# A change to a kernel

A Trainium2 kernel in Tile. Each change is traced through the code before it is run; then its result is given, and at the end why.

## The inputs

From the reference program:

~~~python
D_MODEL = 1024
BATCH = 1
SEQ = 256
DEPTH = 2
GRID_W = 64
CTX_LEN = 256
EPS = 1e-6
N_BRANCH = 3
M_HEADS = 4
M_DH = 128
M_WIDTH = M_HEADS * M_DH
M_CHUNK = 128
M_CONV = 3
M_FGATE_BIAS_LO = 3.0
M_FGATE_BIAS_HI = 6.0
A_HEADS = 8
A_NOPE = 64
A_ROPE = 32
A_VDIM = 64
A_QRANK = 384
A_KVRANK = 256
A_WIDTH = A_HEADS * A_VDIM
ATT_SCALE = (A_NOPE + A_ROPE) ** -0.5
Q_BLOCK = 128
ROPE_THETA = 10000.0
G_GROUPS = 4
G_CHUNK = 128
G_WIDTH = 512
G_DG = G_WIDTH // G_GROUPS
N_GROUPS = 4
EXP_PER_GROUP = 4
N_EXPERTS = N_GROUPS * EXP_PER_GROUP
TOP_K = 2
D_EXPERT = 512
IN_SPLIT = (M_WIDTH, M_WIDTH, M_WIDTH, M_WIDTH, 4 * M_HEADS, A_QRANK, A_KVRANK, A_ROPE,
            G_WIDTH, G_WIDTH, D_MODEL, D_MODEL, D_MODEL)
D_IN = sum(IN_SPLIT)
kernel_name = 'hybrid_mlstm_mla_gmlp_hmoe_diffusion_block'
~~~

The reference program's inputs, by name, type and shape:

~~~text
x: float32 [1, 256, 1024]
c: float32 [1, 1024]
ctx: float32 [1, 256, 1024]
c_ctx: float32 [1024]
w_ada: float32 [2, 1024, 6144]
b_ada: float32 [2, 6144]
norm1: float32 [2, 1024]
norm2: float32 [2, 1024]
final_norm: float32 [1024]
w_in: float32 [2, 1024, 6832]
m_conv: float32 [2, 3, 1024]
m_gate_b: float32 [2, 16]
m_norm: float32 [2, 512]
a_qnorm: float32 [2, 384]
a_wuq: float32 [2, 384, 768]
a_kvnorm: float32 [2, 256]
a_wukv: float32 [2, 256, 1024]
g_ws: float32 [2, 4, 128, 128]
g_bs: float32 [2, 4, 128]
g_vnorm: float32 [2, 512]
w_pa: float32 [2, 512, 1024]
w_pb: float32 [2, 512, 1024]
w_pc: float32 [2, 512, 1024]
w_out: float32 [2, 1024, 1024]
r_group: float32 [2, 1024, 4]
r_group_b: float32 [2, 4]
r_expert: float32 [2, 1024, 16]
r_expert_b: float32 [2, 16]
e_w1: float32 [2, 16, 1024, 512]
e_w3: float32 [2, 16, 1024, 512]
e_w2: float32 [2, 16, 512, 1024]
~~~

## The kernel

This version passes the check below. Parts that the changes do not touch are left out, as marked.

~~~python
from contextlib import ExitStack
import numpy as np
import concourse.bass as bass
import concourse.tile as tile
from concourse import mybir
from concourse.bass import ds
from concourse.masks import make_identity
from concourse._compat import with_exitstack
F32 = mybir.dt.float32
F32R = mybir.dt.float32r
BF16 = mybir.dt.bfloat16
I32 = mybir.dt.int32
AF = mybir.ActivationFunctionType
ALU = mybir.AluOpType
AX = mybir.AxisListType
PSUM = bass.MemoryType.PSUM
DRAM = bass.MemoryType.DRAM
P = 128
D = 1024
KT = 8
TC = 256
T = 512
EPS = 1e-6
NE = 16
DE = 512
NH = 4
AH = 8
ASC = 96 ** -0.5
BIG = float(2 ** 20)
SEGS = ((0, 0, TC), (1, TC, T))
C_BADA, C_N1, C_N2, C_CONV, C_QN, C_KVN, C_MN, C_GVN, C_MGB, C_FN, NVEC = 0, 48, 56, 64, 88, 91, 93, 97, 101, 102, 110
O_MQ, O_MK, O_MV, O_MO, O_MG, O_AQ, O_AKV, O_AKR, O_GU, O_GV, O_BRA, O_BRB, O_BRC = (
    0, 512, 1024, 1536, 2048, 2064, 2448, 2704, 2736, 3248, 3760, 4784, 5808)
PRE0 = 19
HMIX = 3
LATER = 1000
POOL0 = (4,5,7,10)
GAT = (2, 1)
OUT = (3, 4)
AHEAD0 = 8
LATE = 2
WHO0 = "00010011"
WHO1 = "00100000"
POST0 = 19
PRE1 = 16
POST1 = 22
FIRST0 = ['b2']*4+['a']+['h']*4+['a']*2+['wa']*2+['w']*2+['h']*4+['b2']*4+['e2']*2+['t2']*4
RING0 = ['w']*2+['b2']*4+['wa']*2+['h']*8
FIRST1 = ["x"]+["h","h","h","h","w","wa","a","a","a","ah"]+["t2"]*2
RING1 = ["h","h","h","h","w","wa","a","a","a","ah"]
TURN = 8
READY0 = 4
FIXED = 2
WIDE = 10
ORDER = ((0,), (1,), (10, 11), (2,), (3,), (12, 13), (4,), (5,), (14, 15), (6,), (7,), (8,), (9,))
EARLY1 = ((0, 1), (14, 15), (16, 17), (), (), (), ())
WHO = ("01010101", "0101")
TAGS = dict(ad=2, a=9, w=2, wa=2, wh=2, wl=2, h=8, t2=4, e1=2, e2=2, cz=2, b2=6)
SMALL = dict(r8=2, rt=2, gkr=1, mx=4, ars=4, ge=2, dn=2, oh=9, A=2, eq=2, eqm=2, tb=2, sw1=2, frs=2)
class Ctx:
    def t(self, shape, dt, tag, name=None):
        return self.sb.tile(shape, dt, name=name or tag, tag=tag, bufs=TAGS[tag])
    def s(self, shape, dt, tag, name=None):
        return self.sp.tile(shape, dt, name=name or tag, tag=tag, bufs=SMALL.get(tag, 1))
    def mm(self):
        return self.pm.tile([P, 512], F32, name="mm", tag="mm")
    def bank(self, shape, name):
        return self.ps.tile(shape, F32, name=name, tag="sm")
def preload(g, after, func):
    with g.tc.issue_after(after.ins):
        g.nc.scalar.preload_act_table(func)
def mm3(nc, ps, lh, ll, rh, rl, first, last):
    nc.tensor.matmul(ps, lh, rh, start=first, stop=False)
    nc.tensor.matmul(ps, lh, rl, start=False, stop=False)
    return nc.tensor.matmul(ps, ll, rh, start=False, stop=last)
ROWS = dict(a=4, b2=1, cz=1, t2=1, e2=1)
def unit_rows(tag):
    return ROWS.get(tag, 2)
def split_from(g, hi, lo, src, eng=None):
    g.nc.scalar.activation(hi, src, AF.Copy)
    (eng or g.nc.vector).tensor_tensor(lo, src, hi.bitcast(F32), op=ALU.subtract)
class Pipe:
    def __init__(self, g, tags, look, hl_tags):
        self.g, self.tags, self.look, self.hl_tags = g, tags, look, hl_tags
        self.units, self.items, self.raws, self.ready = [], [], {}, []
        self.single, self.half, self.loaded = False, None, 0
        self.pos = self.hl_i = self.pool = self.ahead = 0
    def add(self, key, parts, kt, nk, kind=""):
        tag = self.tags(len(self.units))
        nk = min(unit_rows(tag), nk)
        u = len(self.units)
        self.units.append((tag, parts, kt, nk))
        step = 2 if kind != "raw" else nk
        for o in range(0, nk, step):
            self.items.append((key, kt + o, min(step, nk - o), u, o, kind))
        return nk
    def add_matrix(self, key, parts, K, kind=""):
        kt = 0
        while kt < K:
            kt += self.add(key, parts, kt, K - kt, kind)
    def load(self, n):
        while self.loaded < min(n, len(self.units)):
            self.load_unit(self.loaded)
            self.loaded += 1
    def load_unit(self, u):
# ... lines 106 to 110 left out
        if tag == "x":
# ... lines 112 to 116 left out
            return
        if tag == "ah":
            if self.half is None:
                self.half = g.t([P, 2, 2, 512], F32, "a", "wraw")
# ... lines 121 to 131 left out
    def fill(self, n):
        g = self.g
        while len(self.ready) < min(n, len(self.items)):
# ... lines 135 to 143 left out
            else:
                hi, lo = g.t([P, 2, 512], F32R, "wh", "whi"), g.t([P, 2, 512], F32R, "wl", "wlo")
            self.hl_i += 1
            if kind == "kv":
# ... lines 148 to 157 left out
    def peek(self):
        return self.items[self.pos][0]
    def next(self, key):
        self.fill(self.pos + 1 + self.look)
        k, kt, nk = self.items[self.pos][0:3]
        assert k == key, (k, key)
        r = self.ready[self.pos]
        self.ready[self.pos] = None
        self.pos += 1
        return kt, nk, r
    def matrix(self, key, K):
        kt = 0
        while kt < K:
            k0, nk, r = self.next(key)
            assert k0 == kt
            yield kt, nk, r
            kt += nk
            if self.g.ticking:
                tick(self.g)
            early(self.g)
def sweep(nk, n, last):
    return [(kk, c) for c in range(n) for kk in range(nk)] if last else [(kk, c) for kk in range(nk) for c in range(n)]
def fm_group(g, key, K, nch, rhs, ncols, evac):
    ps = [g.mm() for _ in range(nch)]
    for kt, nk, (hi, lo) in g.pipe.matrix(key, K):
        for kk, c in sweep(nk, nch, kt + nk == K):
            k = kt + kk
            rh, rl = rhs(k, c)
            cs = slice(c * P, (c + 1) * P)
            mm3(g.nc, ps[c][:, 0:ncols[c]], hi[:, kk, cs], lo[:, kk, cs], rh, rl, k == 0, k == K - 1)
    for c in range(nch):
        evac(c, ps[c][:, 0:ncols[c]])
def tm_group(g, key, K, tiles, lhs, evac):
    ps = [g.mm() for _ in tiles]
    for kt, nk, (hi, lo) in g.pipe.matrix(key, K):
        for kk, i in sweep(nk, len(tiles), kt + nk == K):
            k = kt + kk
            lh, ll = lhs(k, tiles[i])
            mm3(g.nc, ps[i], lh, ll, hi[:, kk, :], lo[:, kk, :], k == 0, k == K - 1)
    for i, t in enumerate(tiles):
        evac(t, ps[i])
def ada_load(g, l, col, w, k0, nk, tag):
    per = {"a": 8, "wa": 4, "h": 4}[tag] * 256 // w
    res = []
    for k in range(k0, k0 + nk, per):
        raw = g.t([P, per, w], F32, tag, "adw")
        g.nc.sync.dma_start(raw, g.w_ada[l][k * P:(k + per) * P, col:col + w].rearrange("(k p) f -> p k f", p=P))
        res += [raw[:, i, :] for i in range(per)]
    return res
class Ada:
    def __init__(self, g, l, pieces, w=512):
        self.g, self.l, self.pieces, self.w = g, l, pieces, w
        self.k = 0
    def left(self):
        return 2 * len(self.pieces) - self.k // 4
    def load(self, tag, ahead=0):
        k = self.k + 4 * ahead
        return ada_load(self.g, self.l, self.pieces[k // KT] * self.w, self.w, k % KT, 4, tag)
    def step(self, raws=None, hold=False):
        g = self.g
        nc, l, n, w = g.nc, self.l, len(self.pieces), self.w
        if raws is None:
            raws = self.load("wa")
        if self.k == 0:
            self.ps = g.bank([P, w], "adps")
        for raw in raws:
# ... lines 224 to 230 left out
    def finish(self):
        g = self.g
        nc, l, n, w = g.nc, self.l, len(self.pieces), self.w
        nch = w // P
        ev = g.t([P, 512], F32, "t2", "ev")[:, 0:w]
        nc.scalar.activation(ev, self.ps, AF.Copy)
        po = g.bank([P, nch, 32], "adpo")
        for c in range(nch):
            nc.tensor.matmul(po[:, c, 0:2 * n], ev[:, c * P:(c + 1) * P], g.lsel[:, 0:2 * n], start=True, stop=True)
        i = 0
        while i < n:
            m = i
            while m + 1 < n and self.pieces[m + 1] == self.pieces[m] + 1:
                m += 1
            a, b = nch * self.pieces[i], nch * (self.pieces[m] + 1)
            nc.vector.tensor_tensor(g.ada[l][:, a:b, :].rearrange("p (j c) s -> p c j s", c=nch),
                                    po[:, :, 2 * i:2 * m + 2].rearrange("p c (j s) -> p c j s", s=2),
                                    g.vec[l][:, C_BADA + a:C_BADA + b].rearrange("p (j c) -> p c j", c=nch)[:, :, :, None].to_broadcast([P, nch, m + 1 - i, 2]),
                                    op=ALU.add)
            i = m + 1
class Rows:
    def __init__(self, g, chunks):
        self.g, self.chunks = g, list(chunks)
        self.raws, self.k = [], 0
    def left(self):
        return len(self.chunks) - self.k
    def load(self, n):
        g = self.g
        while len(self.raws) < min(n, len(self.chunks)):
            l, j, _ = self.chunks[len(self.raws)]
            raw = g.t([P, D], F32, "ad", "adw")
            r = (j - 16 if l == 0 else 32 + j) * P
            g.nc.sync.dma_start(raw, g.w_adt[r:r + P, :])
            self.raws.append(raw)
    def step(self):
        g = self.g
        self.load(self.k + 2)
        l, j, conds = self.chunks[self.k]
        raw = self.raws[self.k]
        for s in conds:
            out = raw if s == conds[-1] else g.t([P, D], BF16, "t2", "prod")
            with g.tc.high_priority(offset=-LATER):
                g.nc.vector.tensor_tensor_reduce(out=out, in0=raw, in1=g.cbc[:, s, :], scale=1.0,
                                                 scalar=g.vec[l][:, C_BADA + j:C_BADA + j + 1], op0=ALU.mult, op1=ALU.add,
                                                 accum_out=g.ada[l][:, j, s:s + 1])
        self.raws[self.k] = None
        self.k += 1
def tick(g, n=1):
    for _ in range(n):
        if g.rows.left():
            g.rows.step()
def early(g):
    if g.first:
        g.first.pop(0)()
def norm_sums(g, xcols, width, dve_busy=False, ss=None):
    nc = g.nc
    n = len(xcols)
    ss = g.bank([P, 512], "ss") if ss is None else ss
    for i in range(n):
        sq = g.t([P, 512], F32, "t2", "sq")
        if i % 2 == 0 or dve_busy:
            nc.scalar.activation(sq[:, 0:width], xcols[i], AF.Square)
        else:
            nc.vector.tensor_tensor(sq[:, 0:width], xcols[i], xcols[i], op=ALU.mult)
        r = 32 * (i % 4)
        nc.tensor.matmul(ss[r:r + 32, 0:width], g.ones[:, 0:32], sq[:, 0:width], start=(i < 4), stop=(i + 4 >= n))
    return ss
def token_rstd(g, ss, ng, nt, dim, pt):
    nc = g.nc
    sp = g.t([P, 512], F32, "t2", "sp")
    nc.vector.tensor_copy(sp[0:32 * ng, 0:nt * P], ss[0:32 * ng, 0:nt * P])
    for i in range(nt):
        nc.tensor.matmul(pt[:, i:i + 1], sp[0:32 * ng, i * P:(i + 1) * P], g.lsel[0:32 * ng, 0:1], start=True, stop=True)
    rs = g.s([P, 4], F32, "nrs")
    g.last = nc.scalar.activation(rs[:, 0:nt], pt[:, 0:nt], AF.Sqrt, scale=1.0 / dim, bias=g.eps)
    nc.vector.reciprocal(rs[:, 0:nt], rs[:, 0:nt])
    return rs
def norm_rstd(g, xcols, width, dim, ss=None, between=None):
    nc = g.nc
    nt = width // P
    ss = ss or norm_sums(g, xcols, width)
    rs = token_rstd(g, ss, min(len(xcols), 4), nt, dim, g.bank([P, 4], "sst"))
    if between:
        between()
    rr = g.bank([P, 512], "rr")
    for i in range(nt):
        nc.tensor.matmul(rr[:, i * P:(i + 1) * P], rs[:, i:i + 1].to_broadcast([P, P]), g.ident, start=True, stop=True)
    return rr
def modulation(g, l, which, A):
    nc = g.nc
    sh, sc, nv = (0, 8, C_N1) if which == 1 else (24, 32, C_N2)
    def scale(k, n):
        nc.vector.scalar_tensor_tensor(A[:, k:k + n, :], g.ada[l][:, sc + k:sc + k + n, :], 1.0,
                                       g.vec[l][:, nv + k:nv + k + n, None].to_broadcast([P, n, 2]), op0=ALU.add, op1=ALU.mult)
    return A, lambda k, s: g.ada[l][:, sh + k, s:s + 1], scale
def norm_mixer(g, l, between=None, then=None):
    nc = g.nc
# ... lines 328 to 330 left out
    g.ss = None
    A, B, scale = modulation(g, l, 1, g.s([P, KT, 2], F32, "A"))
    def chunk(k):
        if k % 2 == 0:
            scale(k, 2)
        u = g.t([P, 512], F32, "t2", "u")
        if l and k % HMIX:
            nc.vector.tensor_tensor(u, g.xT[:, k, :], rr, op=ALU.mult)
            for s, a, b in SEGS:
                nc.scalar.activation(u[:, a:b], u[:, a:b], AF.Identity, scale=A[:, k, s:s + 1], bias=B(k, s))
            split_from(g, g.h[k][:, 0, :], g.h[k][:, 1, :], u)
            return
# ... lines 343 to 348 left out
def h_cols(g, k, a, b):
    return g.h[k][:, 0, a:b], g.h[k][:, 1, a:b]
R_LO, R_HI = slice(64, 96), slice(96, 128)
def rotate(g, dst, src):
    nc = g.nc
    t1 = g.s([P, 256], F32, "rt")
    nc.vector.tensor_tensor(t1[R_LO, :], src[R_LO, :], g.rope[R_LO, 0, :], op=ALU.mult)
    t2 = g.s([P, 256], F32, "rt")
    nc.vector.tensor_tensor(t2[R_LO, :], src[R_HI, :], g.rope[R_HI, 1, :], op=ALU.mult)
    nc.vector.tensor_tensor(dst, t1[R_LO, :], t2[R_LO, :], op=ALU.add)
def attention_proj(g, l):
    nc = g.nc
# ... lines 361 to 365 left out
    def ev1(c, ps):
        if c < 3:
            nc.scalar.activation(aqr[:, c, 0:wq], ps, AF.Copy)
        else:
            nc.vector.tensor_copy(g.gkr, ps)
# ... lines 371 to 375 left out
    def normed(raw, rr, n, width, col):
        if n * width <= 1024:
            hl = g.t([P, 2, n, width], F32R, "a", "nhl")
            hi, lo = hl[:, 0], hl[:, 1]
        else:
            hi, lo = [g.t([P, n, width], F32R, "a", "nhl") for _ in range(2)]
        for c in range(n):
            u = g.t([P, 512], F32, "t2", "u")
            nc.vector.scalar_tensor_tensor(u[:, 0:width], raw[:, c, 0:width], g.vec[l][:, col + c:col + c + 1],
                                           rr[:, 0:width], op0=ALU.mult, op1=ALU.mult)
            split_from(g, hi[:, c, 0:width], lo[:, c, 0:width], u[:, 0:width])
        return hi, lo
# ... lines 388 to 402 left out
        def evq(c, ps):
            if c < 2:
                for i in range(2):
                    nc.scalar.activation(qT(gi * 4 + 2 * c + i)[0:64, 0:wq], ps[i * 64:(i + 1) * 64], AF.Copy)
                return
            for i in range(4 if lc else 0):
                nc.scalar.activation(qT(gi * 4 + i)[R_LO, 0:lc], ps[i * 32:(i + 1) * 32, 0:lc], AF.Copy)
            nc.vector.tensor_tensor(rs, ps[:, lc:wq], g.rope[:, 1, :], op=ALU.mult)
            nc.vector.tensor_tensor(rc, ps[:, lc:wq], g.rope[:, 0, :], op=ALU.mult)
# ... lines 412 to 414 left out
        def turn():
            pw = g.bank([P, 256], "pw")
            nc.tensor.matmul(pw, g.swap, rs, start=True, stop=True)
            for i in range(4):
                f = slice(i * 32, (i + 1) * 32)
                nc.vector.tensor_tensor(qT(gi * 4 + i)[R_LO, lc:wq], rc[f], pw[f], op=ALU.add)
# ... lines 421 to 425 left out
        _, _, (hi, lo) = g.pipe.next(("ukv", gi))
# ... lines 427 to 454 left out
def attention(g, l, hp, qT, kT, va, yb):
# ... lines 456 to 458 left out
    for qt in range(q0, 4):
# ... lines 460 to 463 left out
        for h in (2 * hp, 2 * hp + 1):
# ... lines 465 to 469 left out
            nc.vector.tensor_scalar(nm, mx, -ASC, None, op0=ALU.mult)
            pr = g.t([P, 512], F32, "e1", "pr")
            rs = g.s([P, 1], F32, "ars")
            last = nc.scalar.activation(pr[:, 0:w], sc[:, 0:w], AF.Exp, scale=ASC, bias=nm, accum_out=rs)
            rc = g.s([P, 1], F32, "ars", "arc")
            nc.vector.reciprocal(rc, rs)
            nc.vector.tensor_scalar(pr[:, 0:w], pr[:, 0:w], rc, None, op0=ALU.mult)
            pt = g.bank([P, 4, P], "pt")
            for j in range(nk):
                nc.tensor.transpose(pt[:, j, :], pr[:, j * P:(j + 1) * P], g.ident)
            pts.append(g.t([P, 4, P], F32, "e2", "pts"))
            if h % 2:
                nc.vector.tensor_copy(pts[-1][:, 0:nk, :], pt[:, 0:nk, :])
# ... lines 483 to 491 left out
def mlstm_gates(g, l):
# ... lines 493 to 505 left out
    with g.tc.issue_after(last.ins):
        nc.scalar.preload_act_table_set("natural_log_exp_and_others")
    e2 = g.s([P, 4, 2, 4], F32, "ge", "ge2")
    nc.scalar.activation(e2, e, AF.Exp, scale=-1.0)
    e3 = g.s([P, 4, 2, 4], F32, "ge", "ge3")
    nc.scalar.activation(e3, e2, AF.Ln, bias=1.0)
    lf = g.s([P, 4, 2, 4], F32, "lf")
    nc.vector.scalar_tensor_tensor(lf.rearrange("p a b c -> p (a b) c"),
# ... lines 514 to 535 left out
    be = g.s([8, 4], F32, "be")
# ... lines 537 to 558 left out
    M = g.s([P, 4, 2, 4], F32, "M")
# ... lines 560 to 582 left out
def conv_half(g, l, which):
# ... lines 584 to 587 left out
    def evac(c, ps):
        col = C_CONV + which * 4 + c
        wt = lambda tap: g.vec[l][:, col + 8 * tap:col + 8 * tap + 1]
        z = y[:, c, lo_t:T]
        nc.scalar.activation(z, ps, AF.Copy, scale=wt(1))
        for s, x0, x1 in segs:
            x0, x1 = x0 - lo_t, x1 - lo_t
            nc.vector.scalar_tensor_tensor(z[:, x0 + 1:x1], ps[:, x0:x1 - 1], wt(0), z[:, x0 + 1:x1], op0=ALU.mult, op1=ALU.add)
            nc.vector.scalar_tensor_tensor(z[:, x0:x1 - 1], ps[:, x0 + 1:x1], wt(2), z[:, x0:x1 - 1], op0=ALU.mult, op1=ALU.add)
# ... lines 597 to 624 left out
def mlstm(g, l, gates, qc, kc, ktok, v1):
# ... lines 626 to 629 left out
    ST = {}
# ... lines 631 to 633 left out
    for j in range(4):
        for d in range(2):
# ... lines 636 to 638 left out
            if j < 3:
                kw = g.t([P, NH, 129], F32, "b2", "kw")
                nc.vector.tensor_tensor(kw, v1[:, t], ee[:, 2, j, d, :, None].to_broadcast([P, NH, 129]), op=ALU.mult)
                Cn = g.t([P, NH, 129], F32, "b2", "C")
                for hp in range(2):
                    pc = g.bank([P, 2, 129], "pc")
# ... lines 645 to 653 left out
            if need_out:
                if t not in ST:
                    ps = g.bank([P, NH, P], "pst")
                    for h in range(NH):
                        nc.tensor.matmul(ps[:, h, :], kc[:, h, ts_], qc[:, h, ts_], start=True, stop=True)
                    ST[t] = g.t([P, NH, P], F32, "cz", "ST")
                    nc.scalar.activation(ST[t], ps, AF.Copy)
                pw = g.bank([P, NH, P], "pw")
# ... lines 662 to 665 left out
                W = g.t([P, NH, P], F32, "e1", "W")
                for h in range(NH):
                    last = nc.scalar.activation(W[:, h, :], pw[:, h, :], AF.Exp, bias=a_[:, j, d, h:h + 1])
                PT = g.t([P, NH, P], F32, "e1", "PT")
                nc.vector.tensor_tensor(PT, ST[t], W, op=ALU.mult)
                nd = g.t([P, NH, 129], F32, "b2", "nd")
                for hp in range(2):
                    hsl = slice(hp * 2, hp * 2 + 2)
# ... lines 674 to 692 left out
                else:
                    hb = g.t([P, NH, P], F32, "e2", "hb")
                    nc.vector.tensor_tensor(hb, nd[:, :, 0:128], dn[:, :, None].to_broadcast([P, NH, P]), op=ALU.mult)
                    nc.vector.tensor_tensor(hs[:, t], hs[:, t], hb, op=ALU.add)
# ... lines 697 to 699 left out
def out_tiles(l):
    return range(4) if l == 0 else range(2, 4)
def gate_proj(g, l):
    nc = g.nc
    w = g.w_in[l]
    tiles = out_tiles(l)
    lo_t = tiles[0] * P
    res = []
    for off in (O_MO, O_GV):
        dst = g.t([P, 4, 512], F32, "a", "gp")
        tm_group(g, ("gp", off), KT, tiles, lambda k, t: h_cols(g, k, t * P, (t + 1) * P),
                 lambda t, ps, dst=dst: nc.scalar.activation(dst[:, t, :], ps, AF.Copy))
        res.append(dst)
    gu = g.t([P, 4, 512], F32, "a", "gu")
    fm_group(g, "gu", KT, 4, lambda k, c: h_cols(g, k, lo_t, T), [T - lo_t] * 4,
             lambda c, ps: nc.scalar.activation(gu[:, c, lo_t:T], ps, AF.Copy))
    return res[0], res[1], gu
def group_squares(g, ms, src, tiles, eng=None):
    nc = g.nc
    for t in tiles:
        sq = g.t([P, 4, P], F32, "t2", "sqg")
        v = src(t)
        (eng or nc.vector).tensor_tensor(sq, v, v, op=ALU.mult)
        nc.vector.tensor_reduce(ms[:, t, :], sq, axis=AX.X, op=ALU.add)
def gmlp(g, l, gv, gu, ms, after):
    nc = g.nc
    tiles = out_tiles(l)
    lo_t = tiles[0] * P
    gws = g.t([P, 4, P], F32, "t2", "gws")
    nc.gpsimd.dma_start(gws, g.gws_d[l])
    gbs = g.t([P, 4, P], F32, "t2", "gbs")
    nc.gpsimd.dma_start(gbs, g.gbs_d[l:l + 1].to_broadcast([P, 4, P]))
    with g.tc.issue_after(after.ins):
# ... lines 733 to 737 left out
    with g.tc.issue_after(last.ins):
        last = nc.scalar.activation(sl, sl, AF.Sqrt, scale=1.0 / P, bias=g.eps)
    nc.vector.reciprocal(sl, sl)
    ms = ms[:, 0]
    def gated():
        yc = g.t([P, 4, 512], F32, "a", "yc")
        for t in tiles:
# ... lines 745 to 747 left out
            for c in range(4):
                nc.tensor.matmul(ps[:, c, :], v[:, c, :], gws[:, c, :], start=True, stop=True)
            y = g.t([P, 4, P], F32, "t2", "yg")
            ts_ = slice(t * P, (t + 1) * P)
            for c in range(4):
# ... lines 753 to 758 left out
    tiles = out_tiles(l)
# ... lines 760 to 772 left out
def hi_lo(g, wd, name):
    if wd == T:
        return [g.t([P, 4, T], F32R, "a", name) for _ in range(2)]
    t = g.t([P, 2, 4, wd], F32R, "a", name)
    return t[:, 0], t[:, 1]
# ... lines 778 to 786 left out
        def ev(c, ps, half=half):
            sg[c] = g.t([P, 512], F32, "b2", "sg")
            last = nc.scalar.activation(sg[c][:, 0:wd], ps, AF.Sigmoid)
            if mode == 2 and half == 1 and c == 3:
                preload(g, last, AF.Sqrt)
# ... lines 792 to 795 left out
        def ev2(c, ps, half=half):
            dst = y[half][:, c, 0:wd]
            if mode == 0:
                nc.vector.tensor_tensor(dst, ps, sg[c][:, 0:wd], op=ALU.mult)
            else:
                t = g.t([P, 512], F32, "cz", "bt")
                nc.vector.tensor_tensor(t[:, 0:wd], ps, sg[c][:, 0:wd], op=ALU.mult)
                if mode == 1:
                    nc.vector.tensor_tensor(dst, dst, t[:, 0:wd], op=ALU.add)
                else:
                    nc.vector.tensor_tensor(t[:, 0:wd], dst, t[:, 0:wd], op=ALU.add)
                    split_from(g, yHL[half][0][:, c, 0:wd], yHL[half][1][:, c, 0:wd], t[:, 0:wd])
# ... lines 808 to 849 left out
        def modulate(i):
            b = Ada(g, 0, (i, 4 + i), 256)
            for gi in b.pieces:
                b.step(raws[gi], True)
            return b
        first = []
        chunk = norm_mixer(g, l, lambda: first.append(modulate(0)), lambda: first[0].finish())
        def pair(i):
            if i:
                modulate(i).finish()
            chunk(2 * i)
            chunk(2 * i + 1)
# ... lines 862 to 879 left out
    def room():
        if l == 0:
            y.append(g.t([P, 4, T], F32, "a", "y"))
        elif not y:
            yt = g.t([P, 2, 4, TC], F32, "a", "y")
            y.extend([yt[:, 0], yt[:, 1]])
    ys = {O_BRB: yb}
    def between(p):
        if p in (1, 3):
            room()
        if p == GAT[l]:
            ys[O_BRC] = gated()
        if p == OUT[l]:
            ys[O_BRA] = mlstm_out(g, l, hs, smo, ms[:, 1], last)
    def early1(p):
        for u in EARLY1[p]:
            g.st.load_unit(u)
# ... lines 897 to 924 left out
        def ev(c, ps, half=half):
            j = half * 4 + c
            for s, x0, x1 in segs:
                nc.vector.scalar_tensor_tensor(g.xT[:, j, x0:x1], ps[:, x0 - lo_t:x1 - lo_t], g.ada[l][:, 16 + j, s:s + 1],
                                               g.xT[:, j, x0:x1], op0=ALU.mult, op1=ALU.add)
# ... lines 930 to 934 left out
def first_argmax(g, o, v, vmax, shape, tag):
    nc = g.nc
    n = len(shape) - 2
    e = g.s([P, 4] + shape[2:], F32, tag)[:, 0:shape[1]]
    w4 = g.w4[:, None, :] if n == 1 else g.w4[:, None, None, :]
    nc.vector.tensor_tensor(e, v, vmax.to_broadcast(shape), op=ALU.is_equal)
    nc.vector.tensor_tensor(e, e, w4.to_broadcast(shape), op=ALU.mult)
    m = g.s([P, 4] + shape[2:-1] + [1], F32, tag + "m")[:, 0:shape[1]]
    nc.vector.tensor_reduce(m, e, axis=AX.X, op=ALU.max)
    nc.vector.tensor_tensor(o, e, m.to_broadcast(shape), op=ALU.is_equal)
def router_prep(g, l):
# ... lines 946 to 949 left out
    A, B, scale = modulation(g, l, 2, g.cp.tile([P, KT, 2], F32, name="A2", tag="A2"))
    scale(0, KT)
    rwa = g.t([P, 2, KT, 32], F32, "b2", "rwa")
    for s, _, _ in segs:
# ... lines 954 to 958 left out
    evB = g.cp.tile([P, 2], F32, name="evB", tag="evB")
# ... lines 960 to 963 left out
    cb = g.cp.tile([P, 2, 32], F32, name="cb", tag="cb")
# ... lines 965 to 967 left out
    tiles = [g.t([P, 4, P], F32, tag, "diag") for tag in ("e1", "e1", "e2", "e2")[0:2 * ns]]
    for k in range(KT):
        for j, (s, _, _) in enumerate(segs):
# ... lines 971 to 979 left out
        rows = g.t([P, 2, D], F32, "a", "shift")
        rows = {s: [rows[:, s, q * 512:(q + 1) * 512] for q in range(2)] for s in range(2)}
    else:
        rows = {1: [g.t([P, 512], F32, "e2", "shift") for _ in range(2)]}
# ... lines 984 to 988 left out
def route(g, l):
# ... lines 990 to 999 left out
    rwa, cb, diag, rows = g.router
# ... lines 1001 to 1003 left out
    def turned(q):
        res = []
        for i in range(nt):
            pt = g.bank([P, 4, P], "pt")
            for c in range(4):
                k = q * 4 + c
                nc.tensor.matmul(pt[:, c, :], g.xT[:, k, x0 + i * P:x0 + (i + 1) * P], diag[k, seg(i)], start=True, stop=True)
            res.append(pt.rearrange("p c f -> p (c f)"))
        return res
# ... lines 1013 to 1059 left out
    e2 = sm4("e2r", 4, 4)
    nc.vector.scalar_tensor_tensor(e2, o[0], -3.0e38, el, op0=ALU.mult, op1=ALU.add)
    v2 = sm4("v2m", 4, 1)
    nc.vector.tensor_reduce(v2, e2, axis=AX.X, op=ALU.max)
# ... lines 1064 to 1067 left out
    E = sm("E", [P, 4, 16])
# ... lines 1069 to 1115 left out
        for k, dst in ((0, r.wE), (1, w2)):
            nc.vector.tensor_tensor(dst, Ek[:, k, 0:nt].rearrange("p t a b -> p t (a b)"), pw[:, :, k:k + 1].to_broadcast([P, nt, 16]), op=ALU.mult)
        nc.vector.tensor_tensor(r.wE, r.wE, w2, op=ALU.add)
    def columns():
        r.rP, r.wP = sm("rP", [P, 4, NE]), sm("wP", [P, 4, NE])
        ordered(r.rP, r.rp)
        ordered(r.wP, r.wE)
    r.columns = columns
    def order():
        full = [P, NE, NE]
        r.key = key = sm("key", [P, NE])
        nc.vector.scalar_tensor_tensor(key, r.rk[:, nt, :], float(NE), g.tie, op0=ALU.mult, op1=ALU.add)
        more = g.t([P, 512], F32, "t2", "more")[:, 0:NE * NE].rearrange("p (a b) -> p a b", b=NE)
        nc.vector.tensor_tensor(more, key[:, None, :].to_broadcast(full), key[:, :, None].to_broadcast(full), op=ALU.is_gt)
        place = sm("place", [P, NE])
        nc.vector.tensor_reduce(place, more, axis=AX.X, op=ALU.add)
        r.cap = sm("cap", [P, NE])
        nc.vector.tensor_scalar(r.cap, place, WIDE - 0.5, 64.0, op0=ALU.is_lt, op1=ALU.mult)
        nc.vector.tensor_scalar(r.cap, r.cap, 64.0, None, op0=ALU.add)
        r.place = place
    def places():
        full = [P, NE, NE]
        place = r.place
        r.at = sm("at", [P, NE, NE])
# ... lines 1140 to 1146 left out
        for p in range(FIXED, NE):
            g.who[p] = nc.values_load(whoi[0:1, p:p + 1], engines=[mybir.EngineType.SP], min_val=0, max_val=NE - 1,
                                      skip_runtime_bounds_check_because="a place's expert is a sum of one-hot numbers from 0 to 15")
    def ordered(dst, src):
        for i in range(0, nt, 2):
            full = [P, 2, NE, NE]
            t = g.t([P, 512], F32, "t2", "ord").rearrange("p (i a b) -> p i a b", a=NE, b=NE)
            nc.vector.tensor_tensor(t, src[:, i:i + 2, None, :].to_broadcast(full), r.at[:, None, :, :].to_broadcast(full), op=ALU.mult)
            nc.vector.tensor_reduce(dst[:, i:i + 2, :], t, axis=AX.X, op=ALU.add)
    r.weights = weights
    return r
def overflow_tokens(g, r, i, x):
    nc = g.nc
    for q in range(2):
        if r.tok is None:
            row = g.s([P, 512], F32, "ow")
            nc.sync.dma_start(row, g.h2d[i * P:(i + 1) * P, q * 512:(q + 1) * 512])
        else:
            row = r.tok[:, i, q * 512:(q + 1) * 512]
        pt = g.bank([P, 4, P], "pt")
        for c in range(4):
            nc.tensor.transpose(pt[:, c, :], row[:, c * P:(c + 1) * P], g.ident)
        nc.scalar.activation(x[q], pt, AF.Copy)
def overflow_expert(g, l, x, e, put):
    nc = g.nc
    def product(ps, lhs, wsrc, K, cols):
        for k in range(K):
            raw = g.s([P, 512], F32, "ow")
            nc.sync.dma_start(raw, wsrc[l, ds(e, 1), k * P:(k + 1) * P, cols].rearrange("o p f -> p (o f)"))
            nc.tensor.matmul(ps, lhs(k), raw, start=(k == 0), stop=(k == K - 1))
# ... lines 1177 to 1189 left out
        py = g.mm()
# ... lines 1191 to 1208 left out
            def put(q, py):
                nc.vector.scalar_tensor_tensor(acc[q], py, wt[:, i, ds(e, 1)], acc[q], op0=ALU.mult, op1=ALU.add)
            overflow_expert(g, l, x, e, put)
        put_tile(i, acc)
def w2_view(g, l, e, q):
    return g.e_w2[l, e][:, q * 512:(q + 1) * 512]
def moe_rows(g, r, st):
# ... lines 1216 to 1218 left out
    U = len(ORDER)
# ... lines 1220 to 1229 left out
    def slots(e):
# ... lines 1231 to 1247 left out
        if e >= U - LATE:
            tok = g.s([P, 1], F32, "tok")
            nc.vector.scalar_tensor_tensor(tok, tb[:, 0:1], BIG + 256.0, tb[:, 1:2], op0=ALU.add, op1=ALU.add)
            late[e] = [None, g.t([P, 512], F32R, "e2", "C")]
            iota = g.t([P, 512], F32, "t2", "tokens")
            nc.gpsimd.iota(iota, [[1, 512]], base=0, channel_multiplier=0, allow_small_or_imprecise_dtypes=True)
            nc.vector.tensor_scalar(late[e][1], iota, tok, None, op0=ALU.is_equal)
        return ohs
    def slot_weights(e, ohs):
        pt = g.mm()[:, 0:3]
        for i in range(nt):
            if pair[e]:
                for h, p in zip(halves, ORDER[e]):
                    nc.tensor.matmul(pt[h, :], ohs[i][:, h], wp[:, i, p, :], start=(i == 0), stop=(i == nt - 1))
            else:
                nc.tensor.matmul(pt, ohs[i], wp[:, i, ORDER[e][0], :], start=(i == 0), stop=(i == nt - 1))
        nc.vector.tensor_reduce(sw[:, e:e + 1], pt, axis=AX.X, op=ALU.add)
    def weight_planes():
        rest = g.s([P, 4, 16], F32, "rest")
        nc.vector.tensor_copy(wp[:, :, :, 0], r.wP)
        nc.vector.tensor_tensor(rest, r.wP, wp[:, :, :, 0], op=ALU.subtract)
        nc.vector.tensor_copy(wp[:, :, :, 1], rest)
        nc.vector.tensor_tensor(wp[:, :, :, 2], rest, wp[:, :, :, 1], op=ALU.subtract)
    xg = r.xg
    def gather(e):
        nc.gpsimd.indirect_dma_start(out=xg[(e // 2) % 2][:, e % 2, :], out_offset=None, in_=g.h2d,
                                     in_offset=bass.IndirectOffsetOnAxis(ap=idx[:, e, 0:1], axis=0),
                                     bounds_check=n_tok - 1, oob_is_err=False)
# ... lines 1276 to 1289 left out
    def turned(e, G):
        pt = g.bank([P, 4, P], "pt")
        for c in range(4):
            nc.tensor.transpose(pt[:, c, :], G[:, c * P:(c + 1) * P], g.ident)
        if pair[e]:
            gt = g.t([P, 4, P], F32, "cz", "gt")
            nc.scalar.activation(gt, pt, AF.Copy)
            return gt, None
        gh, gl = [g.t([P, 4, P], F32R, "cz", "gtr") for _ in range(2)]
        split_from(g, gh, gl, pt)
        return gh, gl
    def beside(ps, key, K, x):
        for kt, nk, raws in paired(st, key, K):
            for kk in range(nk):
                k = kt + kk
                for h, raw in zip(halves, raws):
                    last = nc.tensor.matmul(ps[h, :], x[:, k, h], raw[:, kk, :], start=(k == 0), stop=(k == K - 1))
            yield last
    def second(e, gh, gl):
        ysb = g.t([P, 2, D], F32R, "a", "yhl") if e in late else g.t([P, D], F32, "a", "ysb")
        for q in range(2):
# ... lines 1311 to 1319 left out
            if e not in late:
                nc.scalar.activation(ysb[:, f], py, AF.Copy, scale=sw[:, e:e + 1])
                continue
            nc.scalar.activation(ysb[:, 0, f], py, AF.Copy, scale=sw[:, e:e + 1])
            nc.vector.scalar_tensor_tensor(ysb[:, 1, f], py, sw[:, e:e + 1], ysb[:, 0, f].bitcast(F32), op0=ALU.mult, op1=ALU.subtract)
            late[e][0] = ysb
# ... lines 1326 to 1330 left out
    def load_sums():
        res = [g.t([P, 2, D], F32, "a", "frow") for _ in range(2)]
        for i in range(nt):
            nc.gpsimd.dma_start(res[i // 2][:, i % 2, :], g.fsum[i * P:(i + 1) * P, :])
        return res
    def add_sums(k):
        pt = g.bank([P, nt, P], "pt")
        for i in range(nt):
            nc.tensor.transpose(pt[:, i, :], fs[i // 2][:, i % 2, k * P:(k + 1) * P], g.ident)
        to_x(k, pt.rearrange("p i c -> p (i c)"), WHO0[k] == "1")
    def total(k, e, ps):
        y, C = late[e]
        for part in range(2):
            nc.tensor.matmul(ps, y[:, part, k * P:(k + 1) * P], C, start=(e == U - LATE and part == 0), stop=(e == U - 1 and part == 1))
    def to_x(k, ps, by_pool):
        t = g.t([P, 512], F32, "t2", "gated") if by_pool else None
        for s, a, b in SEGS:
            x = g.xT[:, k, a:b]
            if by_pool:
                nc.scalar.activation(t[:, a:b], ps[:, a:b], AF.Copy, scale=g.ada[0][:, 40 + k, s:s + 1])
            else:
                nc.vector.scalar_tensor_tensor(x, ps[:, a:b], g.ada[0][:, 40 + k, s:s + 1], x, op0=ALU.mult, op1=ALU.add)
        if by_pool:
            nc.gpsimd.tensor_tensor(g.xT[:, k, :], g.xT[:, k, :], t, op=ALU.add)
# ... lines 1355 to 1362 left out
    with g.tc.If(cnt > 0):
        def put(i, acc):
            for q in range(2):
                rows = g.fsum[i * P:(i + 1) * P, q * 512:(q + 1) * 512]
                old = g.s([P, 512], F32, "ow")
                nc.sync.dma_start(old, rows)
                nc.vector.tensor_tensor(acc[q], acc[q], old, op=ALU.add)
                nc.sync.dma_start(rows, acc[q])
        overflow(g, 0, r, None, put)
    xs = {0: prep(0)}
    pend = None
    for e in range(U):
# ... lines 1375 to 1382 left out
        at = [0, 0]
# ... lines 1384 to 1397 left out
        G = g.t([P, 512], F32, "e1", "G")
# ... lines 1399 to 1430 left out
def moe_chip(g, r, st, cap=64):
# ... lines 1432 to 1437 left out
    def prep(gi):
        oh = g.t([P, 2, 2, P], F32, "e1", "oh2")
        for i in range(nt):
            for s in range(2):
# ... lines 1442 to 1444 left out
                nc.vector.tensor_scalar(oh[:, 1, i, cs], g.iota[:, 0:cap], r.rp[:, i, e:e + 1], wE[:, i, e:e + 1], op0=ALU.is_equal, op1=ALU.mult)
        x = g.t([P, KT, P], F32, "wh", "x1")
        for q in range(2):
            pt = g.bank([P, 4, P], "pt")
# ... lines 1449 to 1457 left out
    def weights(oh):
        pc = g.bank([P, 2, P], "pcw")
        for i in range(nt):
            nc.tensor.transpose(pc[:, i, :], oh[:, 1, i, :], g.ident)
        sw = g.s([P, 1], F32, "sw1")
        nc.vector.tensor_reduce(sw, pc.rearrange("p a b -> p (a b)"), axis=AX.X, op=ALU.max)
        C = g.t([P, 2 * P], F32R, "e2", "C")
        nc.vector.tensor_scalar(C, pc.rearrange("p a b -> p (a b)"), 0.0, None, op0=ALU.is_gt)
        return sw, C
    def whole(gi, q):
        return gi == n - 1 and q == 1
    def second(gi, G, sw, C):
# ... lines 1470 to 1473 left out
        for c in range(4):
            nc.tensor.transpose(pt[:, c, :], G[:, c * P:(c + 1) * P], g.ident)
        gt = g.t([P, 4, P], F32, "b2", "gt")
        nc.scalar.activation(gt, pt, AF.Copy)
        yh = g.t([P, D], F32R, "wl", "yh")
        yl = [None if whole(gi, q) else g.t([P, 512], F32R, "cz", "yl") for q in range(2)]
        for q in range(2):
            py = g.bank([P, 512], "py")
# ... lines 1482 to 1488 left out
            if whole(gi, q):
                yw = g.t([P, 512], F32, "cz", "yw")
                nc.scalar.activation(yw, py, AF.Copy, scale=sw)
                continue
            nc.scalar.activation(yh[:, f], py, AF.Copy, scale=sw)
            nc.vector.scalar_tensor_tensor(yl[q], py, sw, yh[:, f].bitcast(F32), op0=ALU.mult, op1=ALU.subtract)
        for q in range(4):
# ... lines 1496 to 1506 left out
            for c in range(2):
                k = q * 2 + c
                to_x(k, pf[:, c, :])
                sq = g.t([P, 512], F32, "t2", "sq")
                nc.scalar.activation(sq[:, 0:TC], g.xT[:, k, TC:T], AF.Square)
                for i in range(nt):
                    nc.tensor.matmul(ss[i], sq[:, i * P:(i + 1) * P], g.ones[:, 0:1], start=(k == 0), stop=(k == KT - 1))
    def to_x(k, f):
        x = g.xT[:, k, TC:T]
        nc.vector.scalar_tensor_tensor(x, f, g.ada[1][:, 40 + k, 1:2], x, op0=ALU.mult, op1=ALU.add)
# ... lines 1517 to 1520 left out
    for gi in range(n):
        x, oh = xs.pop(gi)
# ... lines 1523 to 1534 left out
        G = g.t([P, 512], F32, "b2", "G")
# ... lines 1536 to 1542 left out
                def put(i, acc):
                    for q in range(2):
                        pt = g.bank([P, 4, P], "pt")
                        for c in range(4):
                            nc.tensor.transpose(pt[:, c, :], acc[q][:, c * P:(c + 1) * P], g.ident)
                        sl = facc[:, q * 4:q * 4 + 4, i * P:(i + 1) * P]
                        nc.vector.tensor_tensor(sl, sl, pt, op=ALU.add)
# ... lines 1550 to 1556 left out
def paired(st, key, K):
    kt = 0
    while kt < K:
        a = st.next(key + (0,))
        b = st.next(key + (1,))
        assert a[0:2] == b[0:2] and a[0] == kt
        yield kt, a[1], (a[2], b[2])
        kt += a[1]
def stream_rows(g):
    n0 = len(FIRST0)
    st = Pipe(g, lambda i: FIRST0[i] if i < n0 else RING0[(i - n0) % len(RING0)], 3, ["w", "a"])
    st.pool, st.ahead = POOL0, AHEAD0
    g.who = {p: p for p in range(FIXED)}
    def of(m, p, cols=slice(0, DE)):
        if p < FIXED:
            return m[0, p][:, cols]
        return lambda: m[0, ds(g.who[p], 1), :, cols].rearrange("o p f -> p (o f)")
    def beside(key, srcs, K):
        kt = 0
        while kt < K:
            u = len(st.units)
            most = min([K - kt] + [unit_rows(st.tags(u + s)) for s in range(2)])
            for s in range(2):
                st.add(key + (s,), [srcs[s]], kt, most, "raw")
            kt += most
    def ys(u):
        for q in range(2):
            srcs = [of(g.e_w2, p, slice(q * 512, (q + 1) * 512)) for p in ORDER[u]]
            if len(srcs) == 2:
                beside(("y", u, q), srcs, 4)
            else:
                st.add_matrix(("y", u, q), srcs, 4)
    for u, places in enumerate(ORDER):
        if len(places) == 2:
            for w, m in enumerate((g.e_w1, g.e_w3)):
                beside(("h", u, w), [of(m, p) for p in places], KT)
        else:
            at = [0, 0]
            while min(at) < KT:
                w = 0 if at[0] <= at[1] else 1
                at[w] += st.add(("h", u, w), [of((g.e_w1, g.e_w3)[w], places[0])], at[w], KT - at[w])
        if u:
            ys(u - 1)
    ys(len(ORDER) - 1)
    return st
def stream_pairs(g):
    n0 = len(FIRST1)
    st = Pipe(g, lambda i: FIRST1[i // 2] if i < 2 * n0 else RING1[(i // 2 - n0) % len(RING1)], 0, [])
    st.ahead = 8
    def add(key, srcs, K, most=4):
        kt = 0
        while kt < K:
            for s in range(2):
                nk = st.add(key + (s,), [srcs[s]], kt, min(most, K - kt), "raw")
            kt += nk
    def ys(gi):
        for q in range(2):
            last = gi == NE // 2 - 1 and q == 1
            add(("y", gi, q), [w2_view(g, 1, 2 * gi + s, q) for s in range(2)], 4, 1 if last else 4)
# ... lines 1616 to 1623 left out
def block_kernel(ctx, tc, x_t, c_t, vecs, w_ada, w_adt, w_in, w_gk, w_uq2, a_wukv, gws, gbs, w_pa, w_pb, w_pc, w_out,
# ... lines 1625 to 1633 left out
    g.cp = cp = ctx.enter_context(tc.tile_pool(name="cp", bufs=1))
    g.sb = ctx.enter_context(tc.tile_pool(name="sb", bufs=1))
    g.pm = ctx.enter_context(tc.tile_pool(name="pm", bufs=4, space=PSUM))
    g.ps = ctx.enter_context(tc.tile_pool(name="ps", bufs=4, space=PSUM))
    dp = ctx.enter_context(tc.tile_pool(name="dp", bufs=1, space=DRAM))
# ... lines 1639 to 1641 left out
    def const(name, shape, src=None, dt=F32, eng=None):
        t = cp.tile(shape, dt, name=name, tag=name)
        if src is not None:
            (eng or nc.scalar).dma_start(t, src)
        return t
    cs = const("cs", [P, KT, 2], c_t, eng=nc.sync)
    g.sc62 = g.t([P, KT, 62], F32, "b2", "sc62")
    nc.vector.memset(g.sc62, 0.0)
    g.xT = const("xT", [P, KT, T])
    for k in range(0, KT, 4):
        nc.sync.dma_start(g.xT[:, k:k + 4, :], x_t[:, k:k + 4, :])
    preload(g, nc.scalar.activation(g.sc62[:, :, 30:32], cs, AF.Silu), AF.Sqrt)
    g.vec = [const("vec0", [P, NVEC], vecs[0])]
    g.lsel = const("lsel", [P, 32], lsel)
    g.ident = const("ident", [P, P])
    make_identity(nc, g.ident)
    g.ones = const("ones", [P, P])
    nc.gpsimd.memset(g.ones, 1.0)
    g.eps = const("eps", [P, 1])
    nc.gpsimd.memset(g.eps, EPS)
    g.triF = const("triF", [P, P])
    nc.gpsimd.affine_select(g.triF, g.ones, [[1, P]], ALU.is_ge, 0.0, base=0, channel_multiplier=-1)
    g.triB = const("triB", [P, P])
    nc.gpsimd.affine_select(g.triB, g.ones, [[-1, P]], ALU.is_ge, 0.0, base=0, channel_multiplier=1)
    g.anti = const("anti", [P, P])
    nc.gpsimd.affine_select(g.anti, g.ones, [[1, P]], ALU.is_equal, 0.0, base=-(P - 1), channel_multiplier=1)
    g.identb = const("identb", [P, P], dt=BF16)
    nc.vector.tensor_copy(g.identb, g.ident)
    g.onesb = const("onesb", [P, P], dt=BF16)
    nc.vector.tensor_copy(g.onesb, g.ones)
    slt = g.t([P, 512], F32, "t2", "sltf")[:, 0:P]
    nc.vector.tensor_tensor(slt, g.triF, g.ident, op=ALU.subtract)
    g.slt = const("slt", [P, P], dt=BF16)
    nc.vector.tensor_copy(g.slt, slt)
    io = g.t([P, 512], F32, "t2", "iotaf")[:, 0:P]
    nc.gpsimd.iota(io, [[1, P]], base=1, channel_multiplier=0, allow_small_or_imprecise_dtypes=True)
    g.iota = const("iota", [P, P], dt=BF16)
    nc.vector.tensor_copy(g.iota, io)
    g.w4 = const("w4", [P, 4])
    nc.gpsimd.iota(g.w4, [[-1, 4]], base=4, channel_multiplier=0, allow_small_or_imprecise_dtypes=True)
    g.num = const("num", [P, NE])
    nc.gpsimd.iota(g.num, [[1, NE]], base=0, channel_multiplier=0, allow_small_or_imprecise_dtypes=True)
    g.tie = const("tie", [P, NE])
    nc.vector.tensor_scalar(g.tie, g.num, -1.0, float(NE - 1), op0=ALU.mult, op1=ALU.add)
    for e in range(FIXED):
        nc.vector.memset(g.tie[:, e:e + 1], BIG - e)
    g.mask = [const(f"mask{d}", [P, P], dt=BF16) for d in range(2)]
    for m, tri in zip(g.mask, (g.triF, g.triB)):
        nc.vector.tensor_scalar(m, tri, -1.0, 1.0e30, op0=ALU.add, op1=ALU.mult)
    io = const("tokens", [P, 4])
    nc.gpsimd.iota(io, [[P, 4]], base=-256, channel_multiplier=1, allow_small_or_imprecise_dtypes=True)
    g.pln = const("pln", [P, 4, 2], dt=BF16)
    nc.vector.memset(g.pln[:, :, 1:2], -BIG)
    nc.vector.tensor_copy(g.pln[:, :, 0:1], io[:, :, None])
    g.lselb = const("lselb", [P, 32], dt=BF16)
    nc.gpsimd.tensor_copy(g.lselb, g.lsel)
    g.rb = [const(f"rb{l}", [P, 32], rb[l:l + 1, :].to_broadcast([P, 32]), eng=nc.gpsimd) for l in range(2)]
    g.rope = const("rope", [P, 2, 256], rope, eng=nc.gpsimd)
    g.swap = const("swap", [P, P], swap, eng=nc.gpsimd)
    g.vec.append(const("vec1", [P, NVEC], vecs[1], eng=nc.gpsimd))
    g.ada = [const(f"ada{l}", [P, 48, 2]) for l in range(2)]
    nc.gpsimd.memset(g.ada[1][:, 16:48, 0:1], 0.0)
    g.brd = [dp.tile([16, P], F32, name=f"brd{l}", tag=f"brd{l}") for l in range(2)]
    g.h2d = dp.tile([512, D], F32, name="h2d", tag="h2d")
    g.fsum = dp.tile([512, D], F32, name="fsum", tag="fsum")
    g.cbc = const("cbc", [P, 2, D])
    for s in range(2):
        for q in range(2):
            pc = g.bank([P, 512], "pcc")
            for c in range(4):
                nc.tensor.matmul(pc[:, c * P:(c + 1) * P], g.sc62[:, q * 4 + c, 30 + s:31 + s].to_broadcast([P, P]), g.ident, start=True, stop=True)
            dst = g.cbc[:, s, q * 512:(q + 1) * 512]
            if q:
                nc.vector.tensor_copy(dst, pc)
            else:
                nc.scalar.activation(dst, pc, AF.Copy)
    g.rows = Rows(g, [(0, j, (0, 1)) for j in range(16, 48)] + [(1, j, (0, 1)) for j in range(16)])
    with tc.tile_pool(name="mx0", bufs=1) as g.sp:
        mixer(g, 0)
    st = stream_rows(g)
    for u in sorted(range(PRE0), key=lambda u: FIRST0[u] in ("w", "wa")):
        st.load_unit(u)
    st.load(PRE0)
    with tc.tile_pool(name="moe0", bufs=1) as g.sp:
        r = route(g, 0)
        st.load(POST0)
        moe_rows(g, r, st)
    g.rows = Rows(g, [(1, j, (1,)) for j in range(16, 48)])
    with tc.tile_pool(name="mx1", bufs=1) as g.sp:
        mixer(g, 1)
    st = g.st
    g.tok = g.t([P, 2, D], F32, "a", "ht")
    st.load(PRE1)
    with tc.tile_pool(name="moe1", bufs=1) as g.sp:
        r = route(g, 1)
        r.counts()
        r.weights()
        st.load(POST1)
        ss = moe_chip(g, r, st)
        rr = g.bank([P, TC], "rr")
        for i, s in enumerate(ss):
            rs = g.s([P, 1], F32, "frs")
            nc.scalar.activation(rs, s, AF.Sqrt, scale=1.0 / D, bias=g.eps)
            nc.vector.reciprocal(rs, rs)
            nc.tensor.matmul(rr[:, i * P:(i + 1) * P], rs.to_broadcast([P, P]), g.ident, start=True, stop=True)
        o = g.t([P, KT, 256], F32, "a", "o")
        for k in range(KT):
            nc.vector.scalar_tensor_tensor(o[:, k, :], g.xT[:, k, TC:T], g.vec[1][:, C_FN + k:C_FN + k + 1], rr, op0=ALU.mult, op1=ALU.mult)
            if k % 2:
                nc.sync.dma_start(out[:, k - 1:k + 1, :], o[:, k - 1:k + 1, :])
def host_layout(inputs):
    f = lambda n: np.asarray(inputs[n])
    A = {}
    xa = np.concatenate([f('ctx')[0], f('x')[0]], axis=0)
    A['x_t'] = xa.T.reshape(KT, P, T).transpose(1, 0, 2)
    A['c_t'] = np.stack([f('c_ctx'), f('c')[0]], axis=-1).reshape(KT, P, 2).transpose(1, 0, 2)
    vecs = np.zeros((2, NVEC, P), np.float32)
    col = lambda a: a.reshape(2, -1, P)
    vecs[:, C_BADA:C_N1] = col(f('b_ada'))
    vecs[:, C_N1:C_N2] = col(f('norm1'))
    vecs[:, C_N2:C_CONV] = col(f('norm2'))
    vecs[:, C_CONV:C_QN] = col(f('m_conv'))
    vecs[:, C_QN:C_KVN] = col(f('a_qnorm'))
    vecs[:, C_KVN:C_MN] = col(f('a_kvnorm'))
    vecs[:, C_MN:C_GVN] = col(f('m_norm'))
    vecs[:, C_GVN:C_MGB] = col(f('g_vnorm'))
    vecs[:, C_MGB, 0:16] = f('m_gate_b')
    vecs[:, C_FN:C_FN + 8] = f('final_norm').reshape(1, 8, P)
    A['vecs'] = vecs.transpose(0, 2, 1)
    A['w_ada'] = f('w_ada')[0:1, :, 0:2 * D]
# ... lines 1772 to 1800 left out
    half = 16
    rows = 256 // 64
    rr = np.repeat(np.arange(rows, dtype=np.float32), 64)
    cc = np.tile(np.arange(64, dtype=np.float32), rows)
    inv = (np.float32(10000.0) ** (-np.arange(0, half, 2, dtype=np.float32) / np.float32(half))).astype(np.float32)
# ... lines 1806 to 1818 left out
_OUT = (P, KT, 256)
def from_chip(o):
    return np.ascontiguousarray(np.asarray(o).transpose(2, 1, 0)).reshape(1, 256, D)
def kernel(**inputs):
# ... lines 1823 to 1826 left out
    for name, a in host_layout(inputs).items():
        arrays[f"in_{name}"] = a
        args.append(nc.dram_tensor(f"in_{name}", a.shape, mybir.dt.from_np(a.dtype), kind="ExternalInput").ap())
    args.append(nc.dram_tensor("out_0", _OUT, F32, kind="ExternalOutput").ap())
# ... lines 1831 to 1835 left out
~~~

## The check

Each version is built for the chip and then run in the instruction-level simulator with its race detector on. The run must end, and the outputs must be finite and agree with the reference within bounds. A version can fail by a data race, a semaphore race, a deadlock, NaN or inf, wrong values, a read of memory that it has not written, or a refusal by the build. The simulator fills memory that was never written with NaN and refuses most reads of bytes that still belong to an earlier tile. Tile gives a tile its slot at its first write; tiles of one tag take their slots in the order in which the code first writes them, while other ready work may be reordered; a deadlock over slots is found when the kernel is built. The race detector takes semaphore waits and drains, with what follows from them, as order. Queue order serves between TensorE's matmuls and transposes, except in the row-tile case below; on another engine it does not order a compute instruction's write after an earlier compute instruction's read, whatever the distance. It also counts as data races, when nothing orders them, two engines on one PSUM bank and 32-partition quadrant, reads included; two matmuls from different row tiles of one tiling mode into one bank and quadrant; and two Pool instructions in which different Q7 cores both read or both write the same 16 partitions, the cores being counted from each operand's start partition. A wait on an engine's compute instruction covers its earlier compute instructions. Most reads of SBUF or PSUM bytes last written under another tensor's name are refused, padding included.

## Change 1, to the kernel above

~~~diff
--- before.py
+++ after.py
@@ -42,20 +42,20 @@
 WHO0 = "00010011"
 WHO1 = "00100000"
 POST0 = 19
-PRE1 = 16
-POST1 = 22
-FIRST0 = ['b2']*4+['a']+['h']*4+['a']*2+['wa']*2+['w']*2+['h']*4+['b2']*4+['e2']*2+['t2']*4
-RING0 = ['w']*2+['b2']*4+['wa']*2+['h']*8
-FIRST1 = ["x"]+["h","h","h","h","w","wa","a","a","a","ah"]+["t2"]*2
-RING1 = ["h","h","h","h","w","wa","a","a","a","ah"]
+PRE1 = 20
+POST1 = 26
+FIRST0 = ['b2']*4+['a']+['h']*4+['a']*2+['wa']*2+['w']*2+['h']*4+['ad']*2+['cb']*2+['b2']*4+['e2']*2+['t2']*4
+RING0 = ['w']*2+['b2']*4+['wa']*2+['h']*8+['ad']*2+['cb']*2
+FIRST1 = ["x","ad","cb"]+["h","h","h","h","w","wa","a","a","a","ah"]+["t2"]*2
+RING1 = ["ad","cb","h","h","h","h","w","wa","a","a","a","ah"]
 TURN = 8
 READY0 = 4
 FIXED = 2
 WIDE = 10
 ORDER = ((0,), (1,), (10, 11), (2,), (3,), (12, 13), (4,), (5,), (14, 15), (6,), (7,), (8,), (9,))
-EARLY1 = ((0, 1), (14, 15), (16, 17), (), (), (), ())
+EARLY1 = ((0, 1, 2, 3, 4, 5), (18, 19), (20, 21), (), (), (), ())
 WHO = ("01010101", "0101")
-TAGS = dict(ad=2, a=9, w=2, wa=2, wh=2, wl=2, h=8, t2=4, e1=2, e2=2, cz=2, b2=6)
+TAGS = dict(ad=2, cb=2, a=9, w=2, wa=2, wh=2, wl=2, h=8, t2=4, e1=2, e2=2, cz=2, b2=6)
 SMALL = dict(r8=2, rt=2, gkr=1, mx=4, ars=4, ge=2, dn=2, oh=9, A=2, eq=2, eqm=2, tb=2, sw1=2, frs=2)
 class Ctx:
     def t(self, shape, dt, tag, name=None):
@@ -270,7 +270,7 @@
         for s in conds:
             out = raw if s == conds[-1] else g.t([P, D], BF16, "t2", "prod")
             with g.tc.high_priority(offset=-LATER):
-                g.nc.vector.tensor_tensor_reduce(out=out, in0=raw, in1=g.cbc[:, s, :], scale=1.0,
+                g.nc.vector.tensor_tensor_reduce(out=out, in0=raw, in1=g.cbc[s], scale=1.0,
                                                  scalar=g.vec[l][:, C_BADA + j:C_BADA + j + 1], op0=ALU.mult, op1=ALU.add,
                                                  accum_out=g.ada[l][:, j, s:s + 1])
         self.raws[self.k] = None
@@ -1704,18 +1704,18 @@
     g.brd = [dp.tile([16, P], F32, name=f"brd{l}", tag=f"brd{l}") for l in range(2)]
     g.h2d = dp.tile([512, D], F32, name="h2d", tag="h2d")
     g.fsum = dp.tile([512, D], F32, name="fsum", tag="fsum")
-    g.cbc = const("cbc", [P, 2, D])
+    g.cbc = [g.t([P, D], F32, "cb", "cbc") for _ in range(2)]
     for s in range(2):
         for q in range(2):
             pc = g.bank([P, 512], "pcc")
             for c in range(4):
                 nc.tensor.matmul(pc[:, c * P:(c + 1) * P], g.sc62[:, q * 4 + c, 30 + s:31 + s].to_broadcast([P, P]), g.ident, start=True, stop=True)
-            dst = g.cbc[:, s, q * 512:(q + 1) * 512]
+            dst = g.cbc[s][:, q * 512:(q + 1) * 512]
             if q:
                 nc.vector.tensor_copy(dst, pc)
             else:
                 nc.scalar.activation(dst, pc, AF.Copy)
-    g.rows = Rows(g, [(0, j, (0, 1)) for j in range(16, 48)] + [(1, j, (0, 1)) for j in range(16)])
+    g.rows = Rows(g, [(0, j, (0, 1)) for j in range(16, 48)] + [(1, j, (0, 1)) for j in range(16)] + [(1, j, (1,)) for j in range(16, 48)])
     with tc.tile_pool(name="mx0", bufs=1) as g.sp:
         mixer(g, 0)
     st = stream_rows(g)
@@ -1726,7 +1726,6 @@
         r = route(g, 0)
         st.load(POST0)
         moe_rows(g, r, st)
-    g.rows = Rows(g, [(1, j, (1,)) for j in range(16, 48)])
     with tc.tile_pool(name="mx1", bufs=1) as g.sp:
         mixer(g, 1)
     st = g.st
~~~

### Trace

1. The hunks in order.
 - Constants: PRE1 16→20 and POST1 22→26. FIRST0 gains `['ad']*2+['cb']*2` at positions 19 to 22, and RING0 gains the same four at its end. FIRST1 and RING1 gain "ad","cb". EARLY1 becomes (0..5), (18,19), (20,21). TAGS gains `cb=2`.
 - `Rows.step`: `g.cbc[:, s, :]` becomes `g.cbc[s]`.
 - `block_kernel`: one constant of [P,2,D] becomes two [P,D] tiles under tag "cb" in pool sb. The destination index follows.
 - `g.rows` takes 32 more chunks, `(1, j, (1,))`, and the second `Rows` object before mixer 1 is gone.

2. Space. The old constant held 2·1024·4 = 8192 bytes per partition in `cp`. The new tag holds 2 slots of 1024·4 = 4096, again 8192, in `sb`. Stream units on "cb" and "ad" have `ROWS.get(tag, 2)` = 2 rows of 512 fp32, 4096 bytes, so no slot grows. The net change is zero.

3. Writers of the new tiles. For s=0,1 and q=0,1, `dst = g.cbc[s][:, q*512:(q+1)*512]` is written by ScalarE (q=0) and VectorE (q=1) from PSUM in fp32. All 1024 columns of both tiles are written before the first `step`. In `step`, `in0=raw` is [P,1024] and `in1=g.cbc[s]` is [P,1024], both SBUF tiles from partition 0. The shapes agree and the start quadrants match.

4. Row arithmetic for the moved chunks. For l=1, `r = (32 + j) * P`: j=16 gives row 6144 and j=47 gives 10112, the same rows as the removed object read. With conds=(1,), `out = raw`, so no "t2" tile is taken. The accumulator goes to `g.ada[1][:, j, 1:2]`. `g.vec[1]` and `g.ada[1]` exist before the mixer. The Pool memset covers `[:, 16:48, 0:1]`, a different column. Nothing reads `ada[1]` entries 16 to 47 until layer 1, so earlier production overwrites nothing.

5. Order of the 80 rows. Chunks 0 to 31 are (0,16..47), then 32 to 47 are (1,0..15), as before. The new ones sit at 48 to 79, so every value that mixer 0 and route 0 need has the same place in the queue.

6. Do all 80 steps run before the "cb" slots change owner? `Rows.load(self.k + 2)` brings at most one raw ahead, on two "ad" slots. Units 19 to 22 of stream 0 are the first other users. `PRE0 = 19` and `POST0 = 19` load only units 0 to 18, whose tags are b2×4, a, h×4, a×2, wa×2, w×2, h×4: none is ad or cb. The reuse therefore starts inside `moe_rows`. A step left for later would still have to read `g.cbc` when a stream unit needs its slot, which could be a deadlock over slots.

7. The steps come from `tick(g)` once per item yielded by `Pipe.matrix` while `g.ticking`. A non-raw item has at most 2 k-tiles, so K=8 gives 4 yields, K=4 gives 2 and K=3 gives 2. An estimate for mixer 0:
 - q, k and v: 12.
 - Two attention projection groups: 8.
 - Two uq groups of K=3: 4.
 - The two `gate_proj` products: 8, and `gu`: 4.
 - Three branches, two halves, (4+2): 36.
 - Two output halves: 8.
 
 The sum is 80, against 80 rows. The groups and the place where `g.ticking` is set are partly in omitted lines, as is any extra `tick(g, n)` (its `n` argument exists for some caller). The estimate meets the need without slack, but the printed lines do not prove it. This remains the open risk.

8. Stream 0 with the new tags. Units 0 to 8 carry 4+4+8 = 16 rows, exactly `("h",0,·)`. Units 9 to 14 carry 4+4+2·4 = 16 rows, `("h",1,·)`. Units 15 to 18 carry the 8 rows of `ys(0)`. Unit 19 starts place pair (10,11) through `beside`: ad/ad gives 2, cb/cb 2, b2/b2 1 and 1, e2/e2 1, t2/t2 1, which is 8 = KT. The next matrix starts with t2/t2 at 1 row. Both members of a pair are added with the same `most`, so `assert a[0:2] == b[0:2]` holds. `POOL0` = (4,5,7,10) lies below 19 and is unmoved.

9. Slot cycles in stream 0. FIRST0 has 33 entries and the ring 20. "ad" is at 19,20 and next at 33+16 = 49,50; "cb" at 21,22 then 51,52. `AHEAD0 = 8` is far below 30, and later 20, units of distance, so the earlier owner should be consumed first; the exact use of `ahead` is omitted. The e2 and t2 units shift from 23..28 to 27..32. They still fall in place pair (10,11), ahead of the `e >= U - LATE` code (e=11,12) that takes e2 and t2. No printed t2 or e2 request falls between.

10. Stream 1 indices. Its tag is `FIRST1[i // 2]`: x 0,1; ad 2,3; cb 4,5; h 6..13; w 14,15; wa 16,17; a 18..23; ah 24,25; t2 26..29. EARLY1's (18,19) and (20,21) are the "a" pairs formerly at 14..17. PRE1=20 stops after the first "a" pair, as 16 did. POST1=26 stops after "ah", as 22 did. The demand on "a" is unchanged.

11. Row splits in stream 1. x, ad, cb, h give 2+2+2+2 = 8 for the first matrix; h, h, h, w give the second. Units are always added for s=0 then s=1, so parity holds and both "ah" halves pair up. Ring reuse of "ad" goes from 2,3 to 30,31, distance 28 against `ahead = 8`.

12. Are ad and cb free during mixer 1, when `early1(0)` loads units 2 to 5? With `g.rows` exhausted, `tick` does nothing, as `if g.rows.left()` shows. The prior owners are stream-0 units, consumed in `moe_rows`. Double loading by the later `st.load(PRE1)` is not new in kind: units 0,1 were already loaded early, and stream 0 loads range(PRE0) and then calls `st.load(PRE0)`, so the omitted head of `load_unit` must cope with an already loaded unit.

13. The removed `Rows` carried no explicit wait. Its ordering role, `ada[1]` before its readers in mixer 1 and router 1, is now met earlier through tracked tiles.

14. Weighing. Space, shapes, row addresses, pairing and index shifts all close. The riskiest new access is `in1=g.cbc[s]` for rows 48 to 79. It is safe if mixer 0 ticks 80 times, and the count in step 7 lands on that figure. If it fell short, slot reuse could bring a deadlock. The forecast is a pass, with that reservation.

Verdict before the run: it passes the check (chance of passing: 75 in 100).

### Result

The version passed the check. It also gave the right result on a Trainium2 chip.

## Why change 1 passed

A near version deadlocked:

~~~text
DeadlockException: Deadlock detected!
Tile wraw_6174 (needed by I-6175, InstDMACopy from kernel.py::129) is waiting for a slot of tag 'cb' of pool 'sb' (bufs=2); all of that tag's slots are held by cbc_146, wraw_6162.
Tile oh_6873 (needed by I-6874, InstTensorScalarPtr from kernel.py::1241) is waiting for a slot of tag 'oh' (without tag= or offset=, a tile's tag is its name) of pool 'moe0' (bufs=9); all of that tag's slots are held by oh_6472, oh_6475, oh_6478, oh_6481, oh_6661, oh_6665, oh_6669, oh_6673, oh_6870.
If the tiles on a line above must be live at the same time, raise bufs= for their tag or give some of them another tag.
  line 1831, in kernel: with tile.TileContext(nc) as tc:
~~~

From that version to this one:

~~~diff
--- before.py
+++ after.py
@@ -1716,5 +1716,5 @@
             else:
                 nc.scalar.activation(dst, pc, AF.Copy)
-    g.rows = Rows(g, [(0, j, (0, 1)) for j in range(16, 48)] + [(1, j, (0, 1)) for j in range(16)])
+    g.rows = Rows(g, [(0, j, (0, 1)) for j in range(16, 48)] + [(1, j, (0, 1)) for j in range(16)] + [(1, j, (1,)) for j in range(16, 48)])
     with tc.tile_pool(name="mx0", bufs=1) as g.sp:
         mixer(g, 0)
@@ -1727,5 +1727,4 @@
         st.load(POST0)
         moe_rows(g, r, st)
-    g.rows = Rows(g, [(1, j, (1,)) for j in range(16, 48)])
     with tc.tile_pool(name="mx1", bufs=1) as g.sp:
         mixer(g, 1)
~~~

The risk is the lifetime of the two `cbc` tiles. They were a private constant and now fill both slots of tag "cb", which the weight stream of `moe_rows` also uses, from its units 21 and 22. A slot changes owner only after the last reader of its old tile, so every `g.rows.step()` that reads `g.cbc[s]` must be able to run before those units.

The line that secures this is the longer list, `+ [(1, j, (1,)) for j in range(16, 48)]`, with the second `g.rows = Rows(...)` removed. All 80 rows are then queued before `mixer(g, 0)`.

The near version created those 32 rows after `moe_rows`. They have `conds` (1,), so they read only `g.cbc[1]`. One slot was freed and went to `wraw_6162`; the other stayed with `cbc_146`, likely `g.cbc[1]`. `wraw_6174` then waited for "cb". Its release depended on row steps written in mixer 1, behind the expert stream. The `oh_6873` line is likely the same stall seen from later experts' selection tiles. That a tag's slots are taken in written order is the check's stated rule; the full slot list comes from the message.

On the passing side, the pass implies that no step is left for mixer 1; `tick` tests `if g.rows.left()` and then does nothing. The replaced kernel kept `cbc` under its own tag in `cp`, so late rows were harmless there.

The trace in hindsight. The forecast was right. Steps 6 and 7 decided it: step 6 named the slot reuse at units 21 and 22 and the rows that must come first, and step 7 counted 12+8+4+8+4+36+8 = 80 ticks against 32+16+32 = 80 rows. Step 7 rested on left-out callers, on the place where `g.ticking` is set and on unseen item sizes. The pass settles that all rows finish before the stream needs the slots, but not that the tick count is exactly 80. Step 9 relied on the omitted use of `ahead`, and step 12 on the omitted head of `load_unit`; the pass settles that neither breaks the build. Step 6 named "a deadlock over slots"; the near run shows the deadlock.

To carry over. When a long-lived constant is moved into a tag that a later weight stream shares, list every later-written reader of it, deferred work queues included, and check that each is written before the stream's first tile that needs that slot.
